# A change to a kernel

A Trainium2 kernel in Tile. Each change is traced through the code before it is run; then its result is given, and at the end why.

## The inputs

From the reference program:

~~~python
D_MODEL = 1024
BATCH = 1
SEQ = 512
DEPTH = 2
N_MIXERS = 2
N_GLA = (DEPTH + 1) // 2
N_MLA = DEPTH // 2
EPS = 1e-6
GLA_HEADS = 4
GLA_DK = D_MODEL // 2 // GLA_HEADS
GLA_DV = D_MODEL // GLA_HEADS
GLA_GATE_RANK = 16
GLA_TAU = 16.0
GLA_CHUNK = 64
MLA_HEADS = 8
MLA_NOPE = 128
MLA_ROPE = 64
MLA_VDIM = 128
MLA_Q_RANK = 384
MLA_KV_RANK = 256
ROPE_THETA = 10000.0
Q_BLOCK = 128
D_FF = -(-8 * D_MODEL // (3 * 256)) * 256
kernel_name = "hybrid_gla_mla_adaln_trunk"
_drawn_inputs = setup_inputs
def setup_inputs(seed: int = 0) -> dict:
    key = jax.random.key(seed)
    ks = jax.random.split(key, 24)
    D = D_MODEL
    f32 = jnp.float32
    def w(k, shape, fan_in):
        return jax.random.normal(k, shape, f32) * (fan_in ** -0.5)
    def gain(k, shape):
        return 1.0 + 0.02 * jax.random.normal(k, shape, f32)
    x = jax.random.normal(ks[0], (BATCH, SEQ, D), f32)
    c = jax.random.normal(ks[1], (BATCH, D), f32)
    offsets = jax.random.randint(ks[2], (BATCH, 1), 0, 4096, dtype=jnp.int32)
    positions = offsets + jnp.arange(SEQ, dtype=jnp.int32)[None, :]
    gla_in = 2 * GLA_HEADS * GLA_DK + 2 * GLA_HEADS * GLA_DV + GLA_GATE_RANK
    mla_in = MLA_Q_RANK + MLA_KV_RANK + MLA_ROPE
    return {
        "x": x,
        "c": c,
        "positions": positions,
        "ada_w": w(ks[3], (DEPTH, D, 6 * D), D),
        "ada_b": 0.02 * jax.random.normal(ks[4], (DEPTH, 6 * D), f32),
        "norm_mix": gain(ks[5], (DEPTH, D)),
        "norm_ffn": gain(ks[6], (DEPTH, D)),
        "gla_w_in": w(ks[7], (N_GLA, D, gla_in), D),
        "gla_w_gate": w(ks[8], (N_GLA, GLA_GATE_RANK, GLA_HEADS * GLA_DK), GLA_GATE_RANK),
        "gla_b_gate": 0.1 * jax.random.normal(ks[9], (N_GLA, GLA_HEADS * GLA_DK), f32),
        "gla_g_out": gain(ks[10], (N_GLA, GLA_DV)),
        "gla_w_out": w(ks[11], (N_GLA, GLA_HEADS * GLA_DV, D), GLA_HEADS * GLA_DV),
        "mla_w_in": w(ks[12], (N_MLA, D, mla_in), D),
        "mla_g_q": gain(ks[13], (N_MLA, MLA_Q_RANK)),
        "mla_w_q_up": w(ks[14], (N_MLA, MLA_Q_RANK, MLA_HEADS * (MLA_NOPE + MLA_ROPE)), MLA_Q_RANK),
        "mla_g_kv": gain(ks[15], (N_MLA, MLA_KV_RANK)),
        "mla_w_kv_up": w(ks[16], (N_MLA, MLA_KV_RANK, MLA_HEADS * (MLA_NOPE + MLA_VDIM)), MLA_KV_RANK),
        "mla_w_out": w(ks[17], (N_MLA, MLA_HEADS * MLA_VDIM, D), MLA_HEADS * MLA_VDIM),
        "ffn_w_in": w(ks[18], (DEPTH, D, 2 * D_FF), D),
        "ffn_w_out": w(ks[19], (DEPTH, D_FF, D), D_FF),
        "final_norm": gain(ks[20], (D,)),
    }
def setup_inputs(seed=0):
    import zlib
    import numpy as np
    out = dict(_drawn_inputs(seed))
    spreads = {}
    factors = {'norm_mix': 3.167,
     'norm_ffn': 3.002,
     'gla_g_out': 5.271,
     'mla_g_q': 8.0,
     'mla_g_kv': 8.0,
     'final_norm': 2.957}
    for name, (base, spread) in spreads.items():
        noise = np.random.default_rng([zlib.crc32(name.encode()), seed]).standard_normal(out[name].shape)
        drawn = base * np.exp(spread * noise) if base else spread * noise
        out[name] = __import__('jax').numpy.asarray(drawn.astype(out[name].dtype))
    for name, factor in factors.items():
        out[name] = (out[name] * factor).astype(out[name].dtype)
    return out
~~~

## The kernel

This version passes the check below. Parts that the changes do not touch are left out, as marked.

~~~python
from contextlib import ExitStack
import numpy as np
import concourse.bass as bass
import concourse.tile as tile
from concourse import mybir
from concourse._compat import with_exitstack
F32 = mybir.dt.float32
F32R = mybir.dt.float32r
BF16 = mybir.dt.bfloat16
I32 = mybir.dt.int32
AF = mybir.ActivationFunctionType
ALU = mybir.AluOpType
AX = mybir.AxisListType
PSUM = bass.MemoryType.PSUM
P = 128
D = 1024
S = 512
KD = D // P
NT = S // P
EPS = 1e-6
H = 4
DK = 128
DV = 256
RANK = 16
TAU = 16.0
MH = 8
NOPE = 128
ROPE = 64
VD = 128
QR = 384
KVR = 256
DFF = 2816
NFF = DFF // P
FF_CHUNKS = ((0, 8), (8, 15), (15, 22))
LEVELS = (1, 2, 4, 8, 16, 32, 64)
C_ADAB = 0
C_NMIX = 96
C_NFFN = 112
C_FIN = 128
C_GOUT = 136
C_BG = 138
C_GQ = 142
C_GKV = 145
C_FREQ = 147
NC_COL = 148
K_ID = 0
K_CAUS = 128
NK_COL = 256
MAGIC = 12582912.0
TWO_PI = 6.283185307179586476925286766559
# ... lines 51 to 63 left out
def trunk(ctx: ExitStack, tc: tile.TileContext, t: dict, out: bass.AP):
    nc = tc.nc
    cst = ctx.enter_context(tc.tile_pool(name="cst", bufs=1))
    wp = ctx.enter_context(tc.tile_pool(name="wp", bufs=3))
    ap_ = ctx.enter_context(tc.tile_pool(name="ada", bufs=2))
    ring = ctx.enter_context(tc.tile_pool(name="ring", bufs=1))
    sm = ctx.enter_context(tc.tile_pool(name="sm", bufs=4))
    att = ctx.enter_context(tc.tile_pool(name="att", bufs=2))
    psm = ctx.enter_context(tc.tile_pool(name="psm", bufs=4, space=PSUM))
    psa = ctx.enter_context(tc.tile_pool(name="psa", bufs=4, space=PSUM))
    NRING = 54
    def R(name, dt=F32, cols=S):
        return ring.tile([P, cols], dt, tag="ring", name=name, bufs=NRING)
    def bank(name):
        return psm.tile([P, S], F32, tag="mm", name=name)
    def abank(name):
        return psa.tile([P, S], F32, tag="aux", name=name)
    cols = cst.tile([P, NC_COL], F32, name="cols")
    kc = cst.tile([P, NK_COL], F32, name="kc")
    lm = cst.tile([P, 7 * 64], I32, name="lm")
    cact = cst.tile([P, D], F32, name="cact")
    x = [cst.tile([P, S], F32, name=f"x{k}") for k in range(KD)]
    ident = kc[:, K_ID:K_ID + P]
    ones = cst.tile([P, 1], F32, name="ones")
    nc.vector.memset(ones, 1.0)
    identr = cst.tile([P, P], F32R, name="identr")
    causr = cst.tile([P, P], F32R, name="causr")
    nc.scalar.dma_start(out=cact, in_=t["c"].to_broadcast([P, D]))
    nc.scalar.dma_start(out=cols, in_=t["cols"])
    nc.scalar.dma_start(out=kc, in_=t["kc"])
    nc.scalar.dma_start(out=lm, in_=t["lm"])
    for k in range(KD):
        nc.sync.dma_start(out=x[k], in_=t["x"][k])
    nc.scalar.activation(out=cact, in_=cact, func=AF.Silu)
    nc.vector.tensor_copy(out=identr, in_=ident)
    nc.vector.tensor_copy(out=causr, in_=kc[:, K_CAUS:K_CAUS + P])
    mod = [[cst.tile([P, KD], F32, name=f"mod{l}_{g}") for g in range(6)] for l in range(2)]
    def ada(l, g, k):
        n = g * KD + k
        w = ap_.tile([P, D], F32, tag="adaw", name="adaw")
        nc.sync.dma_start(out=w, in_=t["ada"][l * 48 + n])
        junk = ap_.tile([P, D], BF16, tag="junk", name="junk", bufs=1)
        m = mod[l][g][:, k:k + 1]
        acc = sm.tile([P, 1], F32, tag="adac", name="adac")
        nc.vector.scalar_tensor_tensor(out=junk, in0=w, scalar=1.0, in1=cact,
                                       op0=ALU.mult, op1=ALU.mult, accum_out=acc)
        nc.vector.tensor_tensor(out=m, in0=acc, in1=cols[:, C_ADAB + l * 48 + n:C_ADAB + l * 48 + n + 1],
                                op=ALU.add)
    gs_t = [[cst.tile([P, KD], F32, name=f"gs{l}_{j}") for j in range(2)] for l in range(2)]
    def gain(l, j, k):
        base = (C_NMIX if j == 0 else C_NFFN) + l * KD + k
        nc.vector.scalar_tensor_tensor(out=gs_t[l][j][:, k:k + 1], in0=mod[l][1 + 3 * j][:, k:k + 1],
                                       scalar=1.0, in1=cols[:, base:base + 1],
                                       op0=ALU.add, op1=ALU.mult)
    last = {}
    def wunit(src, n=1024, home=None):
        raw = wp.tile([P, 1024], F32, tag="raw", name="raw")
        nc.sync.dma_start(out=raw[:, :n], in_=src)
        if home is None:
            wh = wp.tile([P, 1024], F32R, tag="wh", name="wh")
            wl = wp.tile([P, 1024], F32R, tag="wl", name="wl")
        else:
            wh, wl = home
        nc.scalar.copy(out=wh[:, :n], in_=raw[:, :n])
        ins = nc.vector.tensor_tensor(out=wl[:, :n], in0=raw[:, :n], in1=wh[:, :n].bitcast(F32), op=ALU.subtract)
        last["w"] = ins.ins
        return wh, wl
    def mm3(ps, a, b, start, stop):
        (ah, al), (bh, bl) = a, b
        nc.tensor.matmul(ps, lhsT=ah, rhs=bh, start=start, stop=False)
        nc.tensor.matmul(ps, lhsT=ah, rhs=bl, start=False, stop=False)
        nc.tensor.matmul(ps, lhsT=al, rhs=bh, start=False, stop=stop)
    def sl(pair, *idx):
        return pair[0][idx], pair[1][idx]
    FULL = slice(0, S)
    HALVES = (slice(0, S // 2), slice(S // 2, S))
    def proj(ps, w, rhs, wk0=0, c=FULL):
        n = len(rhs)
        for k in range(n):
            wc = slice((wk0 + k) * P, (wk0 + k + 1) * P)
            mm3(ps[:, c], sl(w, slice(None), wc), sl(rhs[k], slice(None), c), k == 0, k == n - 1)
    def split(src, name, hi_scale=None):
        hi = R(name + "h", F32R)
        lo = R(name + "l", F32R)
        nc.scalar.copy(out=hi, in_=src)
        nc.vector.tensor_tensor(out=lo, in0=src, in1=hi.bitcast(F32), op=ALU.subtract)
        return hi, lo
    def rsqrt_small(y, v, n):
        y0 = sm.tile([P, n], I32, tag="rs_y", name="rs_y")
# ... lines 153 to 155 left out
        for it in range(3):
            a = sm.tile([P, n], F32, tag="rs_a", name="rs_a")
            b = sm.tile([P, n], F32, tag="rs_b", name="rs_b")
            nc.vector.tensor_tensor(out=a, in0=cur, in1=cur, op=ALU.mult)
            nc.vector.scalar_tensor_tensor(out=b, in0=a, scalar=-0.5, in1=v, op0=ALU.mult, op1=ALU.mult)
            o = y if it == 2 else sm.tile([P, n], F32, tag="rs_o", name="rs_o")
# ... lines 162 to 164 left out
    def rstd_stats(acc, width, name, c=FULL):
        n = (c.stop - c.start) // P
        with tc.high_priority():
            st = abank(name + "_st")
            for i in range(n):
                nc.tensor.matmul(st[:, i:i + 1], lhsT=acc[:, c.start + i * P:c.start + (i + 1) * P], rhs=ones,
                                 start=(i == 0), stop=(i == n - 1))
            v = sm.tile([P, n], F32, tag="rs_v", name="rs_v")
            nc.vector.tensor_scalar(out=v, in0=st[:, :n], scalar1=1.0 / width, scalar2=EPS,
                                    op0=ALU.mult, op1=ALU.add)
            y = sm.tile([P, n], F32, tag="rs_f", name="rs_f")
            rsqrt_small(y, v, n)
        return y
    def rstd_spread(y, r, name, c=FULL):
        n = (c.stop - c.start) // P
        with tc.high_priority():
            bc = abank(name + "_bc")
            for i in range(n):
                nc.tensor.matmul(bc[:, i * P:(i + 1) * P], lhsT=y[:, i:i + 1].to_broadcast([P, P]), rhs=ident,
                                 start=(i == 0), stop=(i == n - 1))
            nc.scalar.copy(out=r[:, c], in_=bc[:, :n * P])
    def rstd_bcast(acc, width, name):
        r = R(name + "_r")
        rstd_spread(rstd_stats(acc, width, name), r, name)
        return r
    class SumSq:
        def __init__(self):
            self.acc = R("acc")
            self.begun = set()
        def add(self, src, c=FULL):
            if all(i in self.begun for i in range(c.start, c.stop, P)):
                sq = R("sq")
                nc.scalar.activation(out=sq[:, c], in_=src, func=AF.Square)
                nc.vector.tensor_tensor(out=self.acc[:, c], in0=self.acc[:, c], in1=sq[:, c], op=ALU.add)
            else:
                nc.scalar.activation(out=self.acc[:, c], in_=src, func=AF.Square)
                self.begun |= set(range(c.start, c.stop, P))
    def modulated(hk, k, l, j, rstd, c=FULL):
        hi, lo = hk
        u = R("u")
        nc.vector.scalar_tensor_tensor(out=u[:, c], in0=x[k][:, c], scalar=gs_t[l][j][:, k:k + 1], in1=rstd[:, c],
                                       op0=ALU.mult, op1=ALU.mult)
        sh = mod[l][3 * j][:, k:k + 1]
        nc.scalar.activation(out=hi[:, c], in_=u[:, c], func=AF.Identity, bias=sh)
        nc.vector.scalar_tensor_tensor(out=lo[:, c], in0=u[:, c], scalar=sh, in1=hi[:, c].bitcast(F32),
                                       op0=ALU.add, op1=ALU.subtract)
    def h_tiles():
        return [(R("hh", F32R), R("hl", F32R)) for _ in range(KD)]
    def residual(ps, k, l, j, ss, c=FULL):
        ins = nc.vector.scalar_tensor_tensor(out=x[k][:, c], in0=ps[:, c], scalar=mod[l][2 + 3 * j][:, k:k + 1],
                                             in1=x[k][:, c], op0=ALU.mult, op1=ALU.add)
        if ss is not None:
            ss.add(x[k][:, c], c)
        return ins
    def att_tiles():
        return (att.tile([P, 1664], F32R, tag="ah", name="ah"), att.tile([P, 1664], F32R, tag="al", name="al"))
    def att_split(dst, view, src, pview=lambda a: a):
        hi, lo = view(dst[0]), view(dst[1])
        nc.scalar.copy(out=hi, in_=pview(src))
        nc.vector.tensor_tensor(out=lo, in0=pview(src), in1=hi.bitcast(F32), op=ALU.subtract)
    NH = 3
    def out_proj(src, rhs, l, j, nk=KD):
        for n in range(KD):
            w = wunit(src[n], nk * P)
            ps = bank("op")
            proj(ps, w, rhs)
            residual(ps, n, l, j, None)
    def boundary(src, rhs, l, j, nk, name, also=None, grp=None, gl_=None, gj=None, take=None):
        ss = SumSq()
        A, B = HALVES
        nf = KD - NH
        for n in range(nf):
            w = wunit(src[n], nk * P)
            ps = bank("op")
            proj(ps, w, rhs)
            ins = residual(ps, n, l, j, ss)
            if also is not None:
                with tc.issue_after(ins.ins):
                    also(n)
                    if n >= 2:
                        also(n + 3)
        gw = []
        if grp is not None:
            gw = [wunit(grp[u], home=att_tiles()) for u in range(2)]
        ws = [wunit(src[n], nk * P) for n in range(nf, KD)]
        rstd = R("rstd")
        h = h_tiles() if grp is not None else None
        def half(n, c, cut_=None):
            ps = bank("op") if c is A else abank("op")
            for k in range(nk):
                wc = slice(k * P, (k + 1) * P)
                mm3(ps[:, c], sl(ws[n - nf], slice(None), wc), sl(rhs[k], slice(None), c), k == 0, k == nk - 1)
                if cut_ is not None and k == 2:
                    cut_()
# ... lines 259 to 266 left out
        with tc.manual_schedule(engines={mybir.EngineType.PE}):
# ... lines 268 to 277 left out
            with tc.issue_after(last["rs"]):
# ... lines 279 to 282 left out
                group(A, pa, range(2, 6))
                rstd_spread(yb, rstd, name, B)
                group(A, pa, range(6, 8))
                pb = [abank("fg") for _ in range(4)]
                group(B, pb, range(0, 8))
            take(A, pa)
            take(B, pb)
        return h
    ss = SumSq()
    for k in range(KD):
        ss.add(x[k])
    rstd = rstd_bcast(ss.acc, D, "n0")
    h = h_tiles()
    pko = [bank(f"ko{i}") for i in range(4)] + [abank(f"ko{i}") for i in range(4, 8)]
    for k in range(KD):
        with tc.issue_after(last["rs"]):
            ada(0, 1, k)
            ada(0, 0, k)
            gain(0, 0, k)
            w = wunit(t["gla_ko"][k])
        modulated(h[k], k, 0, 0, rstd)
        for i in range(8):
            mm3(pko[i], sl(w, slice(None), slice(i * P, (i + 1) * P)), h[k], k == 0, k == KD - 1)
    wg = R("wg")
    nc.sync.dma_start(out=wg[:RANK], in_=t["wg"])
    wgh, wgl = R("wgh", F32R), R("wgl", F32R)
    nc.scalar.copy(out=wgh[:RANK], in_=wg[:RANK])
    nc.vector.tensor_tensor(out=wgl[:RANK], in0=wg[:RANK], in1=wgh[:RANK].bitcast(F32), op=ALU.subtract)
    gh, gl = R("glrh", F32R), R("glrl", F32R)
    nc.scalar.copy(out=gh[:RANK], in_=pko[0][:RANK])
    nc.vector.tensor_tensor(out=gl[:RANK], in0=pko[0][:RANK], in1=gh[:RANK].bitcast(F32), op=ALU.subtract)
    qk = {}
    def take(nm, hd, ps):
        r = R(nm)
        if nm == "q":
            nc.scalar.mul(r, ps, DK ** -0.5)
        else:
            nc.scalar.copy(out=r, in_=ps)
        qk[(nm, hd)] = r
    heads = {}
    def log_gate(hd):
        ps = abank("gate")
        c = slice(hd * DK, (hd + 1) * DK)
        mm3(ps, (wgh[:RANK, c], wgl[:RANK, c]), (gh[:RANK], gl[:RANK]), True, True)
        b = cols[:, C_BG + hd:C_BG + hd + 1]
        a = R("lga")
        nc.scalar.activation(out=a, in_=ps, func=AF.Abs, bias=b)
        nc.scalar.activation(out=a, in_=a, func=AF.Exp, scale=-1.0)
        nc.scalar.activation(out=a, in_=a, func=AF.Ln, bias=1.0)
        la = R("la")
        nc.vector.tensor_scalar(out=la, in0=ps, scalar1=b, scalar2=0.0, op0=ALU.add, op1=ALU.min)
        nc.vector.tensor_tensor(out=la, in0=la, in1=a, op=ALU.subtract)
        e1 = R("e1")
        nc.scalar.activation(out=e1, in_=la, func=AF.Exp, scale=1.0 / TAU)
        tt = R("tt")
        off, prev, n = 0, la, S
        offs = {}
        while n > 2:
            n //= 2
            pv = prev.rearrange("p (a b) -> p a b", b=2)
            nc.vector.tensor_tensor(out=tt[:, off:off + n], in0=pv[:, :, 0], in1=pv[:, :, 1], op=ALU.add)
            offs[S // n] = off
            prev = tt[:, off:off + n]
            off += n
        et = R("et")
        nc.scalar.activation(out=et[:, :off], in_=tt[:, :off], func=AF.Exp, scale=1.0 / TAU)
        heads[hd] = dict(e1=e1, et=et, offs=offs)
    def head_setup(hd):
        d = heads[hd]
        qs, kr = qk[("q", hd)], qk[("k", hd)]
        dg = R("dg")
        ps = abank("lv0")
        for i in range(NT):
            c = slice(i * P, (i + 1) * P)
            nc.tensor.matmul(ps[:, c], lhsT=kr[:, c], rhs=qs[:, c], start=(i == 0), stop=(i == NT - 1))
        nc.vector.tensor_tensor(out=dg.rearrange("p (a b) -> p a b", b=P),
                                in0=ps.rearrange("p (a b) -> p a b", b=P),
                                in1=ident[:, None, :].to_broadcast([P, NT, P]), op=ALU.mult)
        qf = R("qf")
        nc.vector.tensor_tensor(out=qf, in0=qs, in1=d["e1"], op=ALU.mult)
        d.update(kr=kr, qf=qf, dg=dg)
    def level(hd, li, s):
        d = heads[hd]
        kr, qf, dg = d["kr"], d["qf"], d["dg"]
        ps = abank("lv")
        for i in range(NT):
            c = slice(i * P, (i + 1) * P)
            nc.tensor.matmul(ps[:, i * 64:(i + 1) * 64], lhsT=kr[:, c],
                             rhs=qf[:, c].rearrange("p (a b s) -> p a b s", b=2, s=s)[:, :, 1, :],
                             start=(i == 0), stop=(i == NT - 1))
        na = 64 // s
        o = dg.rearrange("p (t a b s) -> p t a b s", t=NT, b=2, s=s)[:, :, :, 1, :]
        mk = lm[:, li * 64:(li + 1) * 64]
        dd = ps[:, :256]
        if 1 < s < 64:
            mk = mk.rearrange("p (a s) -> p a s", s=s)[:, None, :, :].to_broadcast([P, NT, na, s])
            dd = dd.rearrange("p (t a s) -> p t a s", t=NT, s=s)
        else:
            o = o.rearrange("p t a s -> p t (a s)")
            mk = mk[:, None, :].to_broadcast([P, NT, 64])
            dd = dd.rearrange("p (t a) -> p t a", t=NT)
        nc.vector.copy_predicated(out=o, mask=mk, data=dd)
    def decay(hd, s):
        d = heads[hd]
        e = d["e1"] if s == 1 else d["et"][:, d["offs"][s]:d["offs"][s] + S // s]
        na = S // (2 * s)
        ev = e.rearrange("p (a b) -> p a b", b=2)
        qv = d["qf"].rearrange("p (a b s) -> p a b s", b=2, s=s)[:, :, 1, :]
        kv = d["kr"].rearrange("p (a b s) -> p a b s", b=2, s=s)[:, :, 0, :]
        nc.vector.tensor_tensor(out=qv, in0=qv, in1=ev[:, :, 0:1].to_broadcast([P, na, s]), op=ALU.mult)
        nc.vector.tensor_tensor(out=kv, in0=kv, in1=ev[:, :, 1:2].to_broadcast([P, na, s]), op=ALU.mult)
    def scores(hd):
        d = heads[hd]
        kr, qf = d["kr"], d["qf"]
        pa = abank("od_a")
        pb = abank("od_b")
        c = [slice(i * P, (i + 1) * P) for i in range(NT)]
        nc.tensor.matmul(pa[:, 0:P], lhsT=kr[:, c[0]], rhs=qf[:, c[1]], start=True, stop=False)
        nc.tensor.matmul(pa[:, P:2 * P], lhsT=kr[:, c[2]], rhs=qf[:, c[3]], start=False, stop=True)
        decay(hd, 128)
        nc.tensor.matmul(pb[:, 0:256], lhsT=kr[:, c[0]], rhs=qf[:, 256:512], start=True, stop=False)
        nc.tensor.matmul(pb[:, 256:512], lhsT=kr[:, c[1]], rhs=qf[:, 256:512], start=False, stop=True)
        a = att_tiles()
        at4 = lambda x, o, n, step, cnt: bass.AP(x.tensor, x.offset + o, [list(x.ap[0]), [step, cnt], [1, n]])
        two = lambda w: (lambda x: x.rearrange("p (a b) -> p a b", b=w))
        att_split(a, lambda x: at4(x, 0, P, S, 4), d["dg"], two(P))
        att_split(a, lambda x: at4(x, P, P, 2 * S, 2), pa[:, :256], two(P))
        att_split(a, lambda x: at4(x, 256, 256, 384, 2), pb, two(256))
        d["a"] = a
    def att_pv(po, v, vc, a):
        for j in range(NT):
            n = S - j * P
            mm3(po[:, j * P:], sl(v[j], slice(None), vc), sl(a, slice(None), slice(j * S, j * S + n)),
                j == 0, j == NT - 1)
    vt = {}
    def v_units(g):
        pv = [bank(f"v{i}") for i in range(NT)]
        for u in range(4):
            w = wunit(t["gla_v"][g * 4 + u])
            for kk in range(2):
                k = 2 * u + kk
                for i in range(NT):
                    mm3(pv[i], sl(h[k], slice(None), slice(i * P, (i + 1) * P)),
                        sl(w, slice(None), slice(kk * S, (kk + 1) * S)), k == 0, k == KD - 1)
            if u == 3:
                for i in range(NT):
                    vt[(g, i)] = split(pv[i], "v")
            yield
    def pv_head(hd):
        d = heads[hd]
        g, hh = divmod(hd, 2)
        ssq = SumSq()
        o = []
        for dv in range(2):
            ps = abank("pv")
            att_pv(ps, [vt[(g, j)] for j in range(NT)], slice(hh * DV + dv * P, hh * DV + (dv + 1) * P), d["a"])
            ot = R("o")
            nc.scalar.copy(out=ot, in_=ps)
            ssq.add(ot)
            o.append(ot)
        return o, rstd_bcast(ssq.acc, DV, "no")
    oh = {}
    sr = {}
    def r_tile(n):
        w = wunit(t["gla_r"][n])
        ps = bank("r")
        proj(ps, w, h)
        sr[n] = R("sr")
        nc.scalar.activation(out=sr[n], in_=ps, func=AF.Silu)
    def o_out(hd, o, rs):
        for dv in range(2):
            u = R("ou")
            nc.vector.scalar_tensor_tensor(out=u, in0=o[dv], scalar=cols[:, C_GOUT + dv:C_GOUT + dv + 1],
                                           in1=rs, op0=ALU.mult, op1=ALU.mult)
            last["o"] = nc.vector.tensor_tensor(out=u, in0=u, in1=sr[hd * 2 + dv], op=ALU.mult)
            oh[hd * 2 + dv] = split(u, "oh")
    w = wunit(t["gla_qk"][0])
    take("q", 0, pko[1])
    take("k", 0, pko[2])
    take("k", 1, pko[4])
    take("q", 2, pko[5])
    log_gate(0)
    take("q", 1, pko[3])
    take("k", 2, pko[6])
    take("q", 3, pko[7])
    log_gate(1)
    head_setup(0)
    ps = bank("qk")
    proj(ps, w, h)
    take("k", 3, ps)
    log_gate(2)
    head_setup(1)
    log_gate(3)
    head_setup(2)
    head_setup(3)
    fill = v_units(0)
    for li, s in enumerate(LEVELS):
        for hd in range(H):
            level(hd, li, s)
            decay(hd, s)
        next(fill, None)
    for _ in fill:
        pass
    scores(0)
    scores(1)
    fill = v_units(1)
    next(fill)
    r0 = pv_head(0)
    next(fill)
    r1 = pv_head(1)
    next(fill)
    next(fill)
    scores(2)
    r_tile(0)
    r_tile(1)
    o_out(0, *r0)
    scores(3)
    r_tile(2)
    r_tile(3)
    o_out(1, *r1)
    r2 = pv_head(2)
    r_tile(4)
    r_tile(5)
    o_out(2, *r2)
    r3 = pv_head(3)
    with tc.issue_after(last["o"].ins):
        for k in range(KD):
            ada(0, 2, k)
    r_tile(6)
    r_tile(7)
    o_out(3, *r3)
    oh = [oh[i] for i in range(KD)]
    pend_ada = [(0, 5, k) for k in range(KD)] + [(1, g, k) for g in (1, 0, 2, 4, 3, 5) for k in range(KD)]
    def more_ada(n):
        for _ in range(min(n, len(pend_ada))):
            l, g, k = pend_ada.pop(0)
            ada(l, g, k)
            if g in (1, 4):
                gain(l, g // 3, k)
    def also(n):
        ada(0, 4, n)
        ada(0, 3, n)
        gain(0, 1, n)
    rot = {}
    def rotary():
        pos = R("pos", I32)
        nc.sync.dma_start(out=pos, in_=t["pos"].to_broadcast([P, S]))
        ang = R("ang")
        nc.vector.tensor_copy(out=ang, in_=pos)
        nc.vector.tensor_scalar(out=ang, in0=ang, scalar1=cols[:, C_FREQ:C_FREQ + 1], scalar2=None, op0=ALU.mult)
        kk_ = R("kk")
        def reduce_by(magic, parts):
            nc.vector.tensor_scalar(out=kk_, in0=ang, scalar1=1.0 / TWO_PI, scalar2=magic, op0=ALU.mult, op1=ALU.add)
            nc.vector.tensor_scalar(out=kk_, in0=kk_, scalar1=-magic, scalar2=None, op0=ALU.add)
            for p in parts:
                nc.vector.scalar_tensor_tensor(out=ang, in0=kk_, scalar=-p, in1=ang, op0=ALU.mult, op1=ALU.add)
        reduce_by(MAGIC * 4096.0, _parts(7, 7))
        reduce_by(MAGIC, _parts(11, 4))
        PI = TWO_PI / 2
        nc.vector.tensor_scalar(out=ang, in0=ang, scalar1=3.1415925, scalar2=-3.1415925, op0=ALU.min, op1=ALU.max)
        sin, cos = R("sin"), R("cos")
        nc.scalar.activation(out=sin, in_=ang, func=AF.Sin)
        nc.scalar.activation(out=ang, in_=ang, func=AF.Abs)
        nc.vector.tensor_scalar(out=ang, in0=ang, scalar1=-1.0, scalar2=PI / 2, op0=ALU.mult, op1=ALU.add)
        nc.scalar.activation(out=cos, in_=ang, func=AF.Sin)
        rot["sin"], rot["cos"] = sin, cos
    def ffn(l, prev):
        act = {}
        def glu(i, pg, pu, c=FULL):
            if i not in act:
                act[i] = R("acth", F32R), R("actl", F32R)
            hi, lo = act[i]
            sg = R("sg")
            nc.scalar.activation(out=sg[:, c], in_=pg[:, c], func=AF.Silu)
            ins = nc.vector.tensor_tensor(out=sg[:, c], in0=sg[:, c], in1=pu[:, c], op=ALU.mult)
            nc.scalar.copy(out=hi[:, c], in_=sg[:, c])
            nc.vector.tensor_tensor(out=lo[:, c], in0=sg[:, c], in1=hi[:, c].bitcast(F32), op=ALU.subtract)
            return ins
        def take(c, ps):
            glu(0, ps[0], ps[1], c)
            glu(1, ps[2], ps[3], c)
        h = prev(grp=t["ffn_s"][l * 4:(l + 1) * 4], gl_=l, gj=1, take=take)
        for ci, (a, b) in enumerate(FF_CHUNKS):
            for i in range(max(a, 2), b):
                pr = []
                for gu in range(2):
                    w = wunit(t["ffn_in"][l * 40 + (i - 2) * 2 + gu])
                    ps = bank("f")
                    proj(ps, w, h)
                    pr.append(ps)
                ins = glu(i, *pr)
                if l == 0:
                    with tc.issue_after(ins.ins):
                        more_ada(3)
                        if i == 16:
                            rotary()
            src, rhs = t[f"ffn_o{ci}"][l * KD:(l + 1) * KD], [act[i] for i in range(a, b)]
            if ci < 2:
                out_proj(src, rhs, l, 1, nk=b - a)
        return lambda **kw: boundary(src, rhs, l, 1, b - a, f"nf{l}", **kw)
    nxt = ffn(0, lambda **kw: boundary(t["gla_wo"], oh, 0, 0, KD, "nm0", also=also, **kw))
    kvraw = [R("kvraw") for _ in range(2)]
    kraw = R("kraw")
    cqraw = [R("cqraw") for _ in range(3)]
    def take_c(c, ps):
        for r, p_ in zip(kvraw + [kraw, cqraw[0]], ps):
            nc.scalar.copy(out=r[:, c], in_=p_[:, c])
    h = nxt(grp=t["mla_in"], gl_=1, gj=0, take=take_c)
    def latent(raw, gcol, width, name):
        s2 = SumSq()
        for r in raw:
            s2.add(r)
        rs = rstd_bcast(s2.acc, width, name)
        o = []
        for i, r in enumerate(raw):
            nc.vector.scalar_tensor_tensor(out=r, in0=r, scalar=gcol[:, i:i + 1], in1=rs,
                                           op0=ALU.mult, op1=ALU.mult)
            o.append(split(r, name))
        return o
    ckv = latent(kvraw, cols[:, C_GKV:C_GKV + 2], KVR, "ckv")
    for i in range(2):
        w = wunit(t["mla_in2"][i])
        ps = bank("cq")
        proj(ps, w, h)
        nc.scalar.copy(out=cqraw[1 + i], in_=ps)
    sin, cos = rot["sin"], rot["cos"]
    krb = R("krb")
    HP = P // 2
    nc.vector.tensor_tensor(out=krb[:HP], in0=kraw[HP:], in1=sin[HP:], op=ALU.mult)
    nc.vector.tensor_tensor(out=krb[HP:], in0=kraw[:HP], in1=sin[:HP], op=ALU.mult)
    nc.vector.tensor_tensor(out=kraw, in0=kraw, in1=cos, op=ALU.mult)
    nc.vector.tensor_tensor(out=kraw[:HP], in0=kraw[:HP], in1=krb[:HP], op=ALU.subtract)
    nc.vector.tensor_tensor(out=kraw[HP:], in0=kraw[HP:], in1=krb[HP:], op=ALU.add)
    krh, krl = split(kraw, "krp")
    mv = {}
    def v_half(half):
        w = wunit(t["mla_v"][half])
        for i in range(NT):
            ps = abank("mv")
            for k in range(2):
                mm3(ps, sl(ckv[k], slice(None), slice(i * P, (i + 1) * P)),
                    sl(w, slice(None), slice(k * S, (k + 1) * S)), k == 0, k == 1)
            mv[(half, i)] = split(ps, "mv")
    oh2 = []
    qn, kn = {}, {}
    def kn_proj(half):
        w = wunit(t["mla_kn"][half])
        for hd in range(4 * half, 4 * half + 4):
            pk = abank("pk")
            proj(pk, w, ckv, wk0=2 * (hd % 4))
            kn[hd] = split(pk, "kn")
    v_half(0)
    kn_proj(0)
    gq = cst.tile([P, 3], F32, name="gq")
    nc.vector.tensor_scalar(out=gq, in0=cols[:, C_GQ:C_GQ + 3], scalar1=(NOPE + ROPE) ** -0.5, scalar2=None,
                            op0=ALU.mult)
    cq = latent(cqraw, gq, QR, "cq")
    qstack = {}
    def rope_group(g):
        pr = []
        for i in range(2):
            w = wunit(t["mla_qr"][g * 2 + i], 3 * P)
            ps = abank("qr")
            proj(ps, w, cq)
            pr.append(ps)
        r1, r2, tmp = R("r1"), R("r2"), R("tmp")
        nc.vector.tensor_tensor(out=r1, in0=pr[0], in1=cos, op=ALU.mult)
        nc.vector.tensor_tensor(out=tmp, in0=pr[1], in1=sin, op=ALU.mult)
        nc.vector.tensor_tensor(out=r1, in0=r1, in1=tmp, op=ALU.subtract)
        tmp = R("tmp")
        nc.vector.tensor_tensor(out=r2, in0=pr[0], in1=sin, op=ALU.mult)
        nc.vector.tensor_tensor(out=tmp, in0=pr[1], in1=cos, op=ALU.mult)
        nc.vector.tensor_tensor(out=r2, in0=r2, in1=tmp, op=ALU.add)
        s1 = split(r1, "r1s")
        s2 = split(r2, "r2s")
        for j in range(4):
            st = R("qst", F32R)
            rows = slice(j * 32, (j + 1) * 32)
            for n, src in enumerate((s1[0], s1[1], s2[0], s2[1])):
                nc.gpsimd.dma_start(out=st[n * 32:(n + 1) * 32], in_=src[rows])
            qstack[g * 4 + j] = st
    def qn_proj(hd):
        w = wunit(t["mla_qn"][hd], 3 * P)
        pq = abank("pq")
        proj(pq, w, cq)
        qn[hd] = split(pq, "qn")
    def scores2(hd):
        q, k_ = qn.pop(hd), kn.pop(hd)
        st = qstack.pop(hd)
        pt = []
        for qt in range(NT):
            n = (qt + 1) * P
            qc = slice(qt * P, (qt + 1) * P)
            ps = bank("sc")
            mm3(ps[:, :n], sl(q, slice(None), qc), (k_[0][:, :n], k_[1][:, :n]), True, False)
            nc.tensor.matmul(ps[:, :n], lhsT=st[:, qc], rhs=krh[:, :n], start=False, stop=False)
            nc.tensor.matmul(ps[:, :n], lhsT=st[:, qc], rhs=krl[:, :n], start=False, stop=False)
            nc.tensor.matmul(ps[:, n - P:n], lhsT=identr, rhs=causr, start=False, stop=True)
            mx = sm.tile([P, 1], F32, tag="mx", name="mx")
            nc.vector.tensor_reduce(out=mx, in_=ps[:, :n], axis=AX.X, op=ALU.max, negate=True)
            p = R("p")
            sum_ = sm.tile([P, 1], F32, tag="sum", name="sum")
            nc.scalar.activation(out=p[:, :n], in_=ps[:, :n], func=AF.Exp, bias=mx, accum_out=sum_)
            inv = sm.tile([P, 1], F32, tag="inv", name="inv")
            nc.vector.reciprocal(out=inv, in_=sum_)
            nc.vector.tensor_scalar(out=p[:, :n], in0=p[:, :n], scalar1=inv, scalar2=None, op0=ALU.mult)
            pt.append(p)
        prob[hd] = pt
    def transpose2(hd):
        pt = prob.pop(hd)
        a = att_tiles()
        for j in range(NT):
            tp = abank("tp")
            for qt in range(j, NT):
                nc.tensor.transpose(out=tp[:, (qt - j) * P:(qt - j + 1) * P], in_=pt[qt][:, j * P:(j + 1) * P],
                                    identity=ident)
            n = S - j * P
            att_split(a, lambda x: x[:, j * S:j * S + n], tp[:, :n])
        atts[hd] = a
    def pv2(hd):
        po = abank("po")
        half, hh = divmod(hd, 4)
        att_pv(po, [mv[(half, j)] for j in range(NT)], slice(hh * VD, (hh + 1) * VD), atts.pop(hd))
        oh2.append(split(po, "oh2"))
    prob, atts = {}, {}
    with tc.manual_schedule(engines={mybir.EngineType.PE}):
        rope_group(0)
        qn_proj(0)
        qn_proj(1)
        scores2(0)
        for hd in range(MH):
            if hd == 2:
                v_half(1)
            if hd == 3:
                kn_proj(1)
            if hd + 1 < MH:
                scores2(hd + 1)
            transpose2(hd)
            if hd + 2 < MH:
                qn_proj(hd + 2)
            if hd == 1:
                rope_group(1)
            pv2(hd)
    nxt = ffn(1, lambda **kw: boundary(t["mla_wo"], oh2, 1, 0, KD, "nm1", **kw))
    rstd = nxt()
    for c in HALVES:
        for k in range(KD):
            y = R("y")
            nc.vector.scalar_tensor_tensor(out=y[:, c], in0=x[k][:, c], scalar=cols[:, C_FIN + k:C_FIN + k + 1],
                                           in1=rstd[:, c], op0=ALU.mult, op1=ALU.mult)
            nc.sync.dma_start(out=out[k][:, c], in_=y[:, c])
def _pack(inp):
    f = lambda n: np.ascontiguousarray(np.asarray(inp[n]))
    d = {}
    def kouter(cols_list):
        w = np.concatenate(cols_list, axis=1)
        return np.ascontiguousarray(w.reshape(w.shape[0] // P, P, w.shape[1]))
    def outer(w):
        K, N = w.shape
        return np.ascontiguousarray(
            w.reshape(K // P, P, N // P, P).transpose(2, 1, 0, 3).reshape(N // P, P, K))
    def pairs(w):
        K, N = w.shape
        return np.ascontiguousarray(
            w.reshape(K // 256, 2, P, N).transpose(0, 2, 1, 3).reshape(K // 256, P, 2 * N))
# ... lines 748 to 753 left out
    def put(base, v):
        v = np.asarray(v).reshape(-1, P).T
        colv[:, base:base + v.shape[1]] = v
# ... lines 757 to 765 left out
    put(C_FREQ, np.tile(inv_freq, 4))
# ... lines 767 to 802 left out
    cq, ckv, kr = np.split(mw, [QR, QR + KVR], axis=1)
# ... lines 804 to 821 left out
def kernel(**inputs):
# ... lines 823 to 826 left out
    aps = {n: nc.dram_tensor(f"in_{n}", a.shape, mybir.dt.from_np(a.dtype), kind="ExternalInput").ap()
           for n, a in arrays.items()}
    out = nc.dram_tensor("out", (KD, P, S), F32, kind="ExternalOutput").ap()
# ... lines 830 to 834 left out
~~~

## The check

Each version is built for the chip and then run in the instruction-level simulator with its race detector on. The run must end, and the outputs must be finite and agree with the reference within bounds. A version can fail by a data race, a semaphore race, a deadlock, NaN or inf, wrong values, a read of memory that it has not written, or a refusal by the build. The simulator fills memory that was never written with NaN and refuses most reads of bytes that still belong to an earlier tile. Tile gives a tile its slot at its first write; tiles of one tag take their slots in the order in which the code first writes them, while other ready work may be reordered; a deadlock over slots is found when the kernel is built. The race detector takes semaphore waits and drains, with what follows from them, as order. Queue order serves between TensorE's matmuls and transposes, except in the row-tile case below; on another engine it does not order a compute instruction's write after an earlier compute instruction's read, whatever the distance. It also counts as data races, when nothing orders them, two engines on one PSUM bank and 32-partition quadrant, reads included; two matmuls from different row tiles of one tiling mode into one bank and quadrant; and two Pool instructions in which different Q7 cores both read or both write the same 16 partitions, the cores being counted from each operand's start partition. A wait on an engine's compute instruction covers its earlier compute instructions. Most reads of SBUF or PSUM bytes last written under another tensor's name are refused, padding included.

## Change 1, to the kernel above

~~~diff
--- before.py
+++ after.py
@@ -88,15 +88,11 @@
     nc.vector.memset(ones, 1.0)
     identr = cst.tile([P, P], F32R, name="identr")
     causr = cst.tile([P, P], F32R, name="causr")
-    nc.scalar.dma_start(out=cact, in_=t["c"].to_broadcast([P, D]))
-    nc.scalar.dma_start(out=cols, in_=t["cols"])
-    nc.scalar.dma_start(out=kc, in_=t["kc"])
-    nc.scalar.dma_start(out=lm, in_=t["lm"])
     for k in range(KD):
         nc.sync.dma_start(out=x[k], in_=t["x"][k])
-    nc.scalar.activation(out=cact, in_=cact, func=AF.Silu)
-    nc.vector.tensor_copy(out=identr, in_=ident)
-    nc.vector.tensor_copy(out=causr, in_=kc[:, K_CAUS:K_CAUS + P])
+    nc.scalar.dma_start(out=kc, in_=t["kc"])
+    nc.scalar.dma_start(out=cols, in_=t["cols"])
+    nc.sync.dma_start(out=cact, in_=t["c"].to_broadcast([P, D]))
     mod = [[cst.tile([P, KD], F32, name=f"mod{l}_{g}") for g in range(6)] for l in range(2)]
     def ada(l, g, k):
         n = g * KD + k
@@ -241,8 +237,6 @@
             if also is not None:
                 with tc.issue_after(ins.ins):
                     also(n)
-                    if n >= 2:
-                        also(n + 3)
         gw = []
         if grp is not None:
             gw = [wunit(grp[u], home=att_tiles()) for u in range(2)]
@@ -291,18 +285,28 @@
     ss = SumSq()
     for k in range(KD):
         ss.add(x[k])
-    rstd = rstd_bcast(ss.acc, D, "n0")
+    nc.scalar.activation(out=cact, in_=cact, func=AF.Silu)
+    y0 = rstd_stats(ss.acc, D, "n0")
+    ada(0, 1, 0)
+    ada(0, 0, 0)
+    gain(0, 0, 0)
+    rstd = R("rstd")
+    rstd_spread(y0, rstd, "n0")
     h = h_tiles()
     pko = [bank(f"ko{i}") for i in range(4)] + [abank(f"ko{i}") for i in range(4, 8)]
     for k in range(KD):
         with tc.issue_after(last["rs"]):
-            ada(0, 1, k)
-            ada(0, 0, k)
-            gain(0, 0, k)
+            if k > 0:
+                ada(0, 1, k)
+                ada(0, 0, k)
+                gain(0, 0, k)
             w = wunit(t["gla_ko"][k])
         modulated(h[k], k, 0, 0, rstd)
         for i in range(8):
             mm3(pko[i], sl(w, slice(None), slice(i * P, (i + 1) * P)), h[k], k == 0, k == KD - 1)
+    nc.sync.dma_start(out=lm, in_=t["lm"])
+    nc.vector.tensor_copy(out=identr, in_=ident)
+    nc.vector.tensor_copy(out=causr, in_=kc[:, K_CAUS:K_CAUS + P])
     wg = R("wg")
     nc.sync.dma_start(out=wg[:RANK], in_=t["wg"])
     wgh, wgl = R("wgh", F32R), R("wgl", F32R)
@@ -320,33 +324,40 @@
             nc.scalar.copy(out=r, in_=ps)
         qk[(nm, hd)] = r
     heads = {}
-    def log_gate(hd):
-        ps = abank("gate")
-        c = slice(hd * DK, (hd + 1) * DK)
-        mm3(ps, (wgh[:RANK, c], wgl[:RANK, c]), (gh[:RANK], gl[:RANK]), True, True)
-        b = cols[:, C_BG + hd:C_BG + hd + 1]
-        a = R("lga")
-        nc.scalar.activation(out=a, in_=ps, func=AF.Abs, bias=b)
-        nc.scalar.activation(out=a, in_=a, func=AF.Exp, scale=-1.0)
-        nc.scalar.activation(out=a, in_=a, func=AF.Ln, bias=1.0)
-        la = R("la")
-        nc.vector.tensor_scalar(out=la, in0=ps, scalar1=b, scalar2=0.0, op0=ALU.add, op1=ALU.min)
-        nc.vector.tensor_tensor(out=la, in0=la, in1=a, op=ALU.subtract)
-        e1 = R("e1")
-        nc.scalar.activation(out=e1, in_=la, func=AF.Exp, scale=1.0 / TAU)
-        tt = R("tt")
+    def log_gates():
+        ps, a, la, e1, tt = [], [], [], [], []
+        for hd in range(H):
+            p_ = abank("gate")
+            c = slice(hd * DK, (hd + 1) * DK)
+            mm3(p_, (wgh[:RANK, c], wgl[:RANK, c]), (gh[:RANK], gl[:RANK]), True, True)
+            b = cols[:, C_BG + hd:C_BG + hd + 1]
+            a.append(R("lga"))
+            nc.scalar.activation(out=a[hd], in_=p_, func=AF.Abs, bias=b)
+            la.append(R("la"))
+            nc.vector.tensor_scalar(out=la[hd], in0=p_, scalar1=b, scalar2=0.0, op0=ALU.add, op1=ALU.min)
+        for hd in range(H):
+            nc.scalar.activation(out=a[hd], in_=a[hd], func=AF.Exp, scale=-1.0)
+        for hd in range(H):
+            nc.scalar.activation(out=a[hd], in_=a[hd], func=AF.Ln, bias=1.0)
+            nc.vector.tensor_tensor(out=la[hd], in0=la[hd], in1=a[hd], op=ALU.subtract)
+        for hd in range(H):
+            e1.append(R("e1"))
+            nc.scalar.activation(out=e1[hd], in_=la[hd], func=AF.Exp, scale=1.0 / TAU)
+            tt.append(R("tt"))
         off, prev, n = 0, la, S
         offs = {}
         while n > 2:
             n //= 2
-            pv = prev.rearrange("p (a b) -> p a b", b=2)
-            nc.vector.tensor_tensor(out=tt[:, off:off + n], in0=pv[:, :, 0], in1=pv[:, :, 1], op=ALU.add)
+            for hd in range(H):
+                pv = prev[hd].rearrange("p (a b) -> p a b", b=2)
+                nc.vector.tensor_tensor(out=tt[hd][:, off:off + n], in0=pv[:, :, 0], in1=pv[:, :, 1], op=ALU.add)
             offs[S // n] = off
-            prev = tt[:, off:off + n]
+            prev = [t_[:, off:off + n] for t_ in tt]
             off += n
-        et = R("et")
-        nc.scalar.activation(out=et[:, :off], in_=tt[:, :off], func=AF.Exp, scale=1.0 / TAU)
-        heads[hd] = dict(e1=e1, et=et, offs=offs)
+        for hd in range(H):
+            et = R("et")
+            nc.scalar.activation(out=et[:, :off], in_=tt[hd][:, :off], func=AF.Exp, scale=1.0 / TAU)
+            heads[hd] = dict(e1=e1[hd], et=et, offs=offs)
     def head_setup(hd):
         d = heads[hd]
         qs, kr = qk[("q", hd)], qk[("k", hd)]
@@ -424,10 +435,14 @@
                 for i in range(NT):
                     mm3(pv[i], sl(h[k], slice(None), slice(i * P, (i + 1) * P)),
                         sl(w, slice(None), slice(kk * S, (kk + 1) * S)), k == 0, k == KD - 1)
+            if g == 1 or u > 1:
+                with tc.issue_after(last["w"]):
+                    more_ada(1)
             if u == 3:
                 for i in range(NT):
                     vt[(g, i)] = split(pv[i], "v")
             yield
+    pvs = {}
     def pv_head(hd):
         d = heads[hd]
         g, hh = divmod(hd, 2)
@@ -438,91 +453,104 @@
             att_pv(ps, [vt[(g, j)] for j in range(NT)], slice(hh * DV + dv * P, hh * DV + (dv + 1) * P), d["a"])
             ot = R("o")
             nc.scalar.copy(out=ot, in_=ps)
-            ssq.add(ot)
+            with tc.high_priority():
+                ssq.add(ot)
             o.append(ot)
-        return o, rstd_bcast(ssq.acc, DV, "no")
+        pvs[hd] = o, ssq
+    def o_stats(hd):
+        o, ssq = pvs[hd]
+        pvs[hd] = o, rstd_stats(ssq.acc, DV, "no")
     oh = {}
     sr = {}
-    def r_tile(n):
+    def r_tile(n, cut_=None):
         w = wunit(t["gla_r"][n])
+        with tc.issue_after(last["w"]):
+            more_ada(1)
         ps = bank("r")
-        proj(ps, w, h)
+        for k in range(KD):
+            mm3(ps, sl(w, slice(None), slice(k * P, (k + 1) * P)), h[k], k == 0, k == KD - 1)
+            if cut_ is not None and k == 4:
+                cut_()
         sr[n] = R("sr")
         nc.scalar.activation(out=sr[n], in_=ps, func=AF.Silu)
-    def o_out(hd, o, rs):
+    def o_spread(hd):
+        o, y = pvs[hd]
+        rs = R("no_r")
+        rstd_spread(y, rs, "no")
+        u = [R("ou") for _ in range(2)]
+        with tc.high_priority():
+            for dv in range(2):
+                nc.vector.scalar_tensor_tensor(out=u[dv], in0=o[dv], scalar=cols[:, C_GOUT + dv:C_GOUT + dv + 1],
+                                               in1=rs, op0=ALU.mult, op1=ALU.mult)
+        pvs[hd] = u
+    def o_out(hd):
         for dv in range(2):
-            u = R("ou")
-            nc.vector.scalar_tensor_tensor(out=u, in0=o[dv], scalar=cols[:, C_GOUT + dv:C_GOUT + dv + 1],
-                                           in1=rs, op0=ALU.mult, op1=ALU.mult)
-            last["o"] = nc.vector.tensor_tensor(out=u, in0=u, in1=sr[hd * 2 + dv], op=ALU.mult)
+            u = pvs[hd][dv]
+            nc.vector.tensor_tensor(out=u, in0=u, in1=sr[hd * 2 + dv], op=ALU.mult)
             oh[hd * 2 + dv] = split(u, "oh")
-    w = wunit(t["gla_qk"][0])
-    take("q", 0, pko[1])
-    take("k", 0, pko[2])
-    take("k", 1, pko[4])
-    take("q", 2, pko[5])
-    log_gate(0)
-    take("q", 1, pko[3])
-    take("k", 2, pko[6])
-    take("q", 3, pko[7])
-    log_gate(1)
-    head_setup(0)
-    ps = bank("qk")
-    proj(ps, w, h)
-    take("k", 3, ps)
-    log_gate(2)
-    head_setup(1)
-    log_gate(3)
-    head_setup(2)
-    head_setup(3)
-    fill = v_units(0)
-    for li, s in enumerate(LEVELS):
-        for hd in range(H):
-            level(hd, li, s)
-            decay(hd, s)
-        next(fill, None)
-    for _ in fill:
-        pass
-    scores(0)
-    scores(1)
-    fill = v_units(1)
-    next(fill)
-    r0 = pv_head(0)
-    next(fill)
-    r1 = pv_head(1)
-    next(fill)
-    next(fill)
-    scores(2)
-    r_tile(0)
-    r_tile(1)
-    o_out(0, *r0)
-    scores(3)
-    r_tile(2)
-    r_tile(3)
-    o_out(1, *r1)
-    r2 = pv_head(2)
-    r_tile(4)
-    r_tile(5)
-    o_out(2, *r2)
-    r3 = pv_head(3)
-    with tc.issue_after(last["o"].ins):
-        for k in range(KD):
-            ada(0, 2, k)
-    r_tile(6)
-    r_tile(7)
-    o_out(3, *r3)
-    oh = [oh[i] for i in range(KD)]
-    pend_ada = [(0, 5, k) for k in range(KD)] + [(1, g, k) for g in (1, 0, 2, 4, 3, 5) for k in range(KD)]
+    pend_ada = ([(0, 2, k) for k in range(KD)] + [(0, g, k) for k in range(KD) for g in (4, 3)] +
+                [(0, 5, k) for k in range(KD)] + [(1, g, k) for g in (1, 0, 2, 4, 3, 5) for k in range(KD)])
     def more_ada(n):
         for _ in range(min(n, len(pend_ada))):
             l, g, k = pend_ada.pop(0)
             ada(l, g, k)
             if g in (1, 4):
                 gain(l, g // 3, k)
+    w = wunit(t["gla_qk"][0])
+    take("q", 0, pko[1])
+    take("k", 0, pko[2])
+    take("k", 1, pko[4])
+    take("q", 1, pko[3])
+    take("q", 2, pko[5])
+    take("k", 2, pko[6])
+    take("q", 3, pko[7])
+    with tc.manual_schedule(engines={mybir.EngineType.PE}):
+        log_gates()
+        ps = bank("qk")
+        proj(ps, w, h)
+        take("k", 3, ps)
+        v0, v1 = v_units(0), v_units(1)
+        next(v0)
+        next(v0)
+        for hd in range(H):
+            head_setup(hd)
+        fill = [lambda: next(v0), lambda: next(v0), lambda: r_tile(0), lambda: r_tile(1), lambda: next(v1),
+                lambda: next(v1), lambda: next(v1)]
+        for li, s in enumerate(LEVELS):
+            for hd in range(H):
+                level(hd, li, s)
+                decay(hd, s)
+            fill[li]()
+        scores(0)
+        scores(1)
+        next(v1)
+        pv_head(0)
+        r_tile(2)
+        scores(2)
+        o_stats(0)
+        pv_head(1)
+        scores(3)
+        r_tile(3)
+        o_spread(0)
+        o_out(0)
+        o_stats(1)
+        pv_head(2)
+        r_tile(4)
+        o_spread(1)
+        o_out(1)
+        o_stats(2)
+        pv_head(3)
+        r_tile(5)
+        o_spread(2)
+        o_out(2)
+        o_stats(3)
+        r_tile(6)
+        r_tile(7, lambda: o_spread(3))
+        o_out(3)
+    oh = [oh[i] for i in range(KD)]
     def also(n):
-        ada(0, 4, n)
-        ada(0, 3, n)
-        gain(0, 1, n)
+        if n < 4:
+            more_ada(2)
     rot = {}
     def rotary():
         pos = R("pos", I32)
@@ -588,23 +616,30 @@
         for r, p_ in zip(kvraw + [kraw, cqraw[0]], ps):
             nc.scalar.copy(out=r[:, c], in_=p_[:, c])
     h = nxt(grp=t["mla_in"], gl_=1, gj=0, take=take_c)
-    def latent(raw, gcol, width, name):
-        s2 = SumSq()
-        for r in raw:
-            s2.add(r)
-        rs = rstd_bcast(s2.acc, width, name)
-        o = []
-        for i, r in enumerate(raw):
-            nc.vector.scalar_tensor_tensor(out=r, in0=r, scalar=gcol[:, i:i + 1], in1=rs,
-                                           op0=ALU.mult, op1=ALU.mult)
-            o.append(split(r, name))
+    def latent(raw, gcol, y, name):
+        with tc.high_priority():
+            rs = R(name + "_r")
+            rstd_spread(y, rs, name)
+            o = []
+            for i, r in enumerate(raw):
+                nc.vector.scalar_tensor_tensor(out=r, in0=r, scalar=gcol[:, i:i + 1], in1=rs,
+                                               op0=ALU.mult, op1=ALU.mult)
+                o.append(split(r, name))
         return o
-    ckv = latent(kvraw, cols[:, C_GKV:C_GKV + 2], KVR, "ckv")
+    skv = SumSq()
+    skv.add(kvraw[0])
+    skv.add(kvraw[1])
+    scq = SumSq()
+    scq.add(cqraw[0])
+    ykv = rstd_stats(skv.acc, KVR, "ckv")
+    ckv = latent(kvraw, cols[:, C_GKV:C_GKV + 2], ykv, "ckv")
     for i in range(2):
         w = wunit(t["mla_in2"][i])
         ps = bank("cq")
         proj(ps, w, h)
-        nc.scalar.copy(out=cqraw[1 + i], in_=ps)
+        with tc.high_priority():
+            nc.scalar.copy(out=cqraw[1 + i], in_=ps)
+            scq.add(cqraw[1 + i])
     sin, cos = rot["sin"], rot["cos"]
     krb = R("krb")
     HP = P // 2
@@ -618,11 +653,12 @@
     def v_half(half):
         w = wunit(t["mla_v"][half])
         for i in range(NT):
-            ps = abank("mv")
+            ps = bank("mv") if half == 0 else abank("mv")
             for k in range(2):
                 mm3(ps, sl(ckv[k], slice(None), slice(i * P, (i + 1) * P)),
                     sl(w, slice(None), slice(k * S, (k + 1) * S)), k == 0, k == 1)
             mv[(half, i)] = split(ps, "mv")
+            yield
     oh2 = []
     qn, kn = {}, {}
     def kn_proj(half):
@@ -631,12 +667,13 @@
             pk = abank("pk")
             proj(pk, w, ckv, wk0=2 * (hd % 4))
             kn[hd] = split(pk, "kn")
-    v_half(0)
-    kn_proj(0)
+            yield
+    def run(gen, n=None):
+        for _ in gen if n is None else zip(range(n), gen):
+            pass
     gq = cst.tile([P, 3], F32, name="gq")
     nc.vector.tensor_scalar(out=gq, in0=cols[:, C_GQ:C_GQ + 3], scalar1=(NOPE + ROPE) ** -0.5, scalar2=None,
                             op0=ALU.mult)
-    cq = latent(cqraw, gq, QR, "cq")
     qstack = {}
     def rope_group(g):
         pr = []
@@ -666,11 +703,11 @@
         pq = abank("pq")
         proj(pq, w, cq)
         qn[hd] = split(pq, "qn")
-    def scores2(hd):
-        q, k_ = qn.pop(hd), kn.pop(hd)
-        st = qstack.pop(hd)
-        pt = []
-        for qt in range(NT):
+    def scores2(hd, qts):
+        q, k_ = qn[hd], kn[hd]
+        st = qstack[hd]
+        pt = prob.setdefault(hd, [])
+        for qt in qts:
             n = (qt + 1) * P
             qc = slice(qt * P, (qt + 1) * P)
             ps = bank("sc")
@@ -687,17 +724,21 @@
             nc.vector.reciprocal(out=inv, in_=sum_)
             nc.vector.tensor_scalar(out=p[:, :n], in0=p[:, :n], scalar1=inv, scalar2=None, op0=ALU.mult)
             pt.append(p)
-        prob[hd] = pt
     def transpose2(hd):
         pt = prob.pop(hd)
         a = att_tiles()
-        for j in range(NT):
+        for js in ((0,), (1,), (2, 3)):
             tp = abank("tp")
-            for qt in range(j, NT):
-                nc.tensor.transpose(out=tp[:, (qt - j) * P:(qt - j + 1) * P], in_=pt[qt][:, j * P:(j + 1) * P],
-                                    identity=ident)
-            n = S - j * P
-            att_split(a, lambda x: x[:, j * S:j * S + n], tp[:, :n])
+            off = 0
+            for j in js:
+                for qt in range(j, NT):
+                    nc.tensor.transpose(out=tp[:, off:off + P], in_=pt[qt][:, j * P:(j + 1) * P], identity=ident)
+                    off += P
+            off = 0
+            for j in js:
+                n = S - j * P
+                att_split(a, lambda x: x[:, j * S:j * S + n], tp[:, off:off + n])
+                off += n
         atts[hd] = a
     def pv2(hd):
         po = abank("po")
@@ -706,22 +747,31 @@
         oh2.append(split(po, "oh2"))
     prob, atts = {}, {}
     with tc.manual_schedule(engines={mybir.EngineType.PE}):
+        vg, kg = v_half(0), kn_proj(0)
+        run(vg, 2)
+        ycq = rstd_stats(scq.acc, QR, "cq")
+        run(vg)
+        run(kg, 1)
+        cq = latent(cqraw, gq, ycq, "cq")
+        run(kg)
         rope_group(0)
         qn_proj(0)
         qn_proj(1)
-        scores2(0)
+        scores2(0, range(NT))
         for hd in range(MH):
-            if hd == 2:
-                v_half(1)
-            if hd == 3:
-                kn_proj(1)
-            if hd + 1 < MH:
-                scores2(hd + 1)
-            transpose2(hd)
             if hd + 2 < MH:
                 qn_proj(hd + 2)
+            if hd + 1 < MH:
+                scores2(hd + 1, range(2))
+            transpose2(hd)
             if hd == 1:
                 rope_group(1)
+            if hd == 2:
+                run(kn_proj(1))
+            if hd == 4:
+                run(v_half(1))
+            if hd + 1 < MH:
+                scores2(hd + 1, range(2, NT))
             pv2(hd)
     nxt = ffn(1, lambda **kw: boundary(t["mla_wo"], oh2, 1, 0, KD, "nm1", **kw))
     rstd = nxt()
~~~

### Trace

1. The hunks, in order.
 - Prologue: `x` loads go first on sync; `kc` and `cols` on scalar; `cact` on sync. `lm`, `identr`, `causr` are filled later.
 - `boundary`: `also(n + 3)` for `n >= 2` is gone.
 - Opening norm: Silu after the squares; `rstd_stats`, `ada` and `gain` for k=0, then `rstd_spread`. The k loop skips k=0.
 - `log_gates` handles four heads together: aux banks, ring tiles `lga`, `la`, `e1`, `tt`, `et`.
 - `v_units` and `r_tile` pop modulation work through `more_ada(1)`.
 - `pv_head` is divided into `o_stats`, `o_spread`, `o_out`. `pend_ada` grows by (0,2,k) and (0,4/3,k). A PE manual schedule covers the GLA part.
 - `also(n)` becomes `if n < 4: more_ada(2)`.
 - MLA: `latent` takes a ready `y`; `v_half` and `kn_proj` become generators; `scores2` takes a range; `transpose2` packs j=2,3 in one bank; the loop order changes.

2. Prologue. Could a constant be read before it is loaded? `cact` is written by its DMA, then by Silu, then read by `ada(0, 1, 0)`. `kc` is loaded before `rhs=ident` in `rstd_spread`. `lm` is loaded after the k loop and first read in `level`. `identr` and `causr` are written before `scores2`. Each writer precedes its reader in the code, and Tile derives the waits. This closes.

3. Opening modulation. The pre-loop calls write column 0 of `mod[0][1]`, `mod[0][0]` and `gs_t[0][0]`; the loop under `if k > 0` writes columns 1 to 7. `modulated(h[k], k, 0, 0, rstd)` follows each one. All eight columns exist. The line that sets `last["rs"]` is left out, but the passing kernel reads it after the same `rstd_stats` path, which still runs first.

4. `log_gates` and banks. The aux tag has 4 slots, held by ko4..ko7. Do the four gates get them? `take` reads pko[4], [5], [6], [7] before the manual block, so each slot's release depends on copies already issued. `bank("qk")` takes a slot of ko0 to ko3, whose readers, the `gh`/`gl` split and `take`, stand before it in the code. Tree: n=256 with off=0, n=128 with off=256, n=64 with off=384, down to n=2; the offsets end at 510, within 512. `prev` is a list per head in every trip. No cycle appears.

5. Generators and mm banks. v0 is advanced twice before the levels and twice in `fill`, 4 yields. v1 is advanced three times in `fill` and once after `scores(1)`, 4 yields, so no StopIteration. v0's four mm banks are split at u=3, before `r_tile(0)`. v1 holds four banks from fill[4] until its fourth `next`; no `bank()` call comes between, and `r_tile(2)` is later. No slot deadlock.

6. Attention tiles (`att`, 2 bufs). `scores(0)` and `scores(1)` take both; `scores(2)` comes after `pv_head(0)`, and `scores(3)` after `pv_head(1)`. Each reuse waits for a reader that stands earlier in the PE order. `o_out(0)` needs sr 0,1; `o_out(1)` sr 2,3; `o_out(2)` sr 4,5; `o_out(3)` sr 6,7. All are made beforehand.

7. Modulation count. Which entries of `pend_ada` are popped before the first `boundary` needs them? The list starts with 8 entries (0,2,k), indices 0..7, then (0,4,0),(0,3,0),(0,4,1),(0,3,1) and so on, indices 8..23. Entries 22 and 23 are (0,4,7) and (0,3,7).
 - `if g == 1 or u > 1`: v0 pops at u=2 and u=3, 2; v1 pops at u=0..3, 4.
 - `r_tile` 0..7: 8.
 - Sum before the boundary: 14. That covers (0,2,k) for all k, and (0,4/3,k) for k=0..2.

8. In `boundary`, `nf = KD - NH` is 5, so `also(n)` runs for n=0..4. With `if n < 4: more_ada(2)`, n=0 pops 14,15 (k=3); n=1 16,17 (k=4); n=2 18,19 (k=5); n=3 20,21 (k=6); n=4 pops nothing. The total is 22, and 24 are needed. Before the change, `also` reached 0..4 directly and 5,6,7 by `also(n + 3)`, so all eight columns were complete. Now column 7 of `mod[0][4]`, `mod[0][3]` and `gs_t[0][1]` has no writer at this point.

9. Does anything read column 7 there? `prev(grp=..., gl_=l, gj=1, take=take)` with l=0 asks the boundary for modulated tiles, and the visible calls run `group(A, pa, range(6, 8))` and `group(B, pb, range(0, 8))`. The body of `group` is left out. The returned `h` feeds `proj(ps, w, h)`, which reads all eight entries, and `modulated` for k=7 reads `gs_t[l][j][:, k:k + 1]` and `mod[l][3 * j][:, k:k + 1]`. The next pops are `more_ada(3)` in `ffn` after the first `glu` of the loop, behind those reads in the code. The hidden lines are unchanged by the diff, and the old kernel needed no modulation from them, so they offer no sign of a substitute writer.

10. Can scheduling rescue it? The later `ada(0,3,7)` and `gain(0,1,7)` follow the reads in program order, so Tile makes them wait for those reads. The `cst` columns are each written once, so the bytes are untouched when read. The simulator holds NaN there; the read itself is of memory never written.

11. Remaining places. Later pops: 80 entries less 22 leave 58, and `ffn(0)` offers 20 × 3 = 60, so layer 1 is complete. `run(vg, 2)` uses `zip(range(n), gen)`, which exhausts the range first and loses no item. `transpose2` for (2,3) writes 256 + 128 = 384 columns, inside one bank. `kn_proj(1)` at hd=2 precedes `scores2(4)` at hd=3; `v_half(1)` at hd=4 precedes `pv2(4)`; `rope_group(1)` at hd=1 precedes the use of `qstack[4]`. `latent(cqraw, ...)` follows both `scq.add` calls. These hold.

12. Weighing. The one fault found is the count of 22 against 24. It does not depend on the schedule: column 7 of the FFN shift and gain for layer 0 is read before any write. The forecast is a read of never-written memory; its NaN would otherwise reach the outputs, so NaN is the second-ranked form. The only reservation is the unseen body of `group`.

Verdict before the run: it reads memory that it has not written, or goes out of bounds (chance of passing: 4 in 100).

### Result

The version read memory that it had not written, or went out of bounds.

~~~text
RuntimeError: Attempt to read data for sbuf tensor gs0_1_119 (id: 34) accessed memory that's uninitialized
~~~

## Trying a fix

Step 8 found it: 22 pops before the reads against 24 needed. The message's `gs0_1` is `gs_t[0][1]`, whose column 7 lacks `gain(0, 1, 7)`; the suffix 119 and id 34 are tool labels. Dropping `if n < 4:` supplies entries 22 and 23, shift column included.

~~~diff
--- before.py
+++ after.py
@@ -550,6 +550,5 @@
     oh = [oh[i] for i in range(KD)]
     def also(n):
-        if n < 4:
-            more_ada(2)
+        more_ada(2)
     rot = {}
     def rotary():
~~~

Five calls of `also` now pop 10 entries, and 14 + 10 = 24 ends exactly at (0,3,7), before the modulated reads. The 56 entries left fit into the 60 pops of `ffn(0)`; (0,5,k) still lands within its first chunk. The version before the change also issued modulation at n=4, so slots should hold. The remaining risk is a second fault later in the rewritten attention part, which the first one hid. Chance of passing: 88 in 100.

The patched version passed the check.

The run confirms that popping in all five `also` calls cures the fault, and no second fault showed; the patched version was not run on a chip. Besides the dependencies of the two extra entries, it queues their VectorE instructions behind the residual of n=4, through `tc.issue_after(ins.ins)`, and lets `ffn(0)` pop each later entry two places earlier. It gives up the guard that left n=4 without modulation work. Another place to mend is `if g == 1 or u > 1:`: popping in the first two units of `v_units(0)` as well would make up the same count of 24 (not run).

## Why change 1 failed

The code decides the case: a column must be written before it is read. Tile derives dependencies from program order, so it cannot move a write ahead of a read of the same bytes that stands before it in the code. Before the change, `also(n)` and `also(n + 3)` named their columns outright, so no count of earlier pops mattered. A chip would be harmed too, because it would scale by leftover SBUF bytes (not run).

The trace in hindsight. Steps 7 and 8 decided it, and the recount agrees. Step 9 linked column 7 to `modulated`; it rested partly on the left-out body of `group`, and the message supports it, though it prints no column. Step 1 is false in "The k loop skips k=0": only `ada` and `gain` are guarded by `if k > 0`, while `wunit`, `modulated` and `mm3` still run for k=0. The pass of the patched version settles for the simulator the doubts closed in steps 2 to 6 and 11.

To carry over. When direct per-column production is replaced by pops from a shared queue, count the pops made before each consumer against the index of the last entry it needs, including pops in generators and under conditions.
